# A change to a kernel

A Trainium2 kernel in raw Bass. Each change is traced through the code before it is run; then its result is given, and at the end why.

## The inputs

From the reference program:

~~~python
D_MODEL = 1024
BATCH = 1
SEQ = 256
DEPTH = 2
GRID_W = 64
CTX_LEN = 256
D_FF = 2816
CONV_WIDTH = 31
CONV_PAD = (CONV_WIDTH - 1) // 2
N_Q_HEADS = 16
N_KV_HEADS = 4
HEAD_DIM = 64
WINDOW = 128
BLOCK = 128
ROPE_BASE = 10000.0
NORM_EPS = 1e-6
N_MOD = 9
N_CONV_LAYERS = (DEPTH + 1) // 2
N_ATTN_LAYERS = DEPTH // 2
Q_DIM = N_Q_HEADS * HEAD_DIM
KV_DIM = N_KV_HEADS * HEAD_DIM
N_HEADS = D_MODEL // HEAD_DIM
MOBA_HEADS = N_HEADS // 2
DIL_HEADS = N_HEADS - MOBA_HEADS
MOBA_BLOCK = 256
MOBA_TOPK = 3
MOBA_QCHUNK = 16
DIL_PAIRS = ((128, 1), (512, 4), (2048, 16))
DIL_BLOCK = 128
NSA_HEADS = N_HEADS
NSA_GROUPS = 4
NSA_HPG = NSA_HEADS // NSA_GROUPS
NSA_CMP_LEN = 32
NSA_CMP_STRIDE = 16
NSA_CMP_HIDDEN = 2 * HEAD_DIM
NSA_SEL_BLOCK = 64
NSA_SEL_TOPN = 16
NSA_WINDOW = 512
NSA_WIN_BLOCK = 128
NSA_QCHUNK = 32
NSA_FORCE = 1.0e6
REL_BUCKETS = 32
REL_MAX_DIST = 2048
FFN_HIDDEN = -((-8 * D_MODEL) // (3 * 256)) * 256
PLE_DIM = 256
N_EVEN = (DEPTH + 1) // 2
def setup_inputs(seed=0):
    out = dict(first_inputs(seed))
    for name, value in second_inputs(seed + 1).items():
        if name != "x":
            out[name + "_2"] = value
    return out
def setup_inputs(seed=0):
    import zlib
    import numpy as np
    out = dict(_drawn_inputs(seed))
    spreads = {}
    factors = {'conv_pw1_b': 8.0,
     'conv_dw_b': 5.316,
     'conv_ln_b': 7.179,
     'conv_pw2_b': 4.038,
     'attn_sink': 8.0,
     'norm_mix_2': 8.0,
     'norm_ffn_2': 5.176,
     'norm_ple_2': 200.0,
     'qn_moba_2': 8.0,
     'kn_moba_2': 8.0,
     'qn_dil_2': 8.0,
     'kn_dil_2': 8.0,
     'qn_nsa_2': 8.0,
     'kn_cmp_2': 100.314,
     'kn_slc_2': 8.0,
     'kn_win_2': 8.0,
     'cmp_k_pos_2': 8.0,
     'cmp_k_b1_2': 64.0,
     'cmp_k_b2_2': 187.564,
     'cmp_v_pos_2': 24.371,
     'cmp_v_b1_2': 200.0,
     'cmp_v_b2_2': 64.0}
    for name, (base, spread) in spreads.items():
        noise = np.random.default_rng([zlib.crc32(name.encode()), seed]).standard_normal(out[name].shape)
        drawn = base * np.exp(spread * noise) if base else spread * noise
        out[name] = jnp.asarray(drawn.astype(out[name].dtype))
    for name, factor in factors.items():
        out[name] = (out[name] * factor).astype(out[name].dtype)
    return out
~~~

## The kernel

This version passes the check below. Parts that the changes do not touch are left out, as marked.

~~~python
from contextlib import ExitStack
import numpy as np
import concourse.bass as bass
from concourse import mybir
F32 = mybir.dt.float32
F32R = mybir.dt.float32r
ALU = mybir.AluOpType
ACT = mybir.ActivationFunctionType
AX = mybir.AxisListType
P = 128
D = 1024
DT = D // P
S = 256
# ... lines 14 to 17 left out
SLAB = SLAB_K * SLAB_N
FIRST, SECOND = slice(0, SLAB // 2), slice(SLAB // 2, SLAB)
# ... lines 20 to 94 left out
class Stage:
    def __init__(self, kind, slabs=0, T=S, mod=None, layer=0, ada=0, gate=None, how=None, gain=None, what=None):
        self.kind, self.slabs, self.T, self.mod, self.layer = kind, slabs, T, mod, layer
        self.ada, self.gate, self.how, self.gain, self.what = ada, gate, how, gain, what
        self.late, self.feeds, self.norm, self.both, self.direct = False, None, None, False, False
# ... lines 100 to 106 left out
def place_operands(plan):
    home = 0
    for st in plan:
        if st.kind == "norm":
            home = 0 if st.T == 2 * S and plan[plan.index(st) + 1].kind != "qkv" else 48
        st.home = home
        st.g_home = 80 if st.T == 2 * S else 0
def make_plan():
    st = [Stage("start"), Stage("ada", ada=10)]
    both = 2 * S
    for layer in range(2):
        st += [Stage("mods", mod=0, layer=layer, gate=None if layer else False),
               Stage("norm", T=both, how="mod", mod=0)]
# ... lines 120 to 122 left out
        st += [Stage("mods", mod=1, layer=layer),
               Stage("norm", T=both, how="mod", mod=1)]
        if layer == 1:
            st.insert(-1, Stage("mods", mod=2, layer=1))
        if layer == 0:
            st += [Stage("pw1", 8, T=both), Stage("conv"), Stage("pw2", 4, T=both, mod=1),
                   Stage("mods", mod=2, layer=0, gate=False),
                   Stage("norm", T=both, how="mod", mod=2),
                   Stage("up", 22, T=both, ada=22), Stage("mods", mod=2, layer=0, gate=True),
                   Stage("down", 12, T=both, mod=2)]
        else:
            st += [Stage("qkv", 6), Stage("att", what="window"), Stage("wo", 4, T=S, mod=1),
                   Stage("norm", T=S, how="mod", mod=2)]
            st += ffn_stages(1, S, mod=2)
    st[-1].both = True
    for layer in range(2):
        st += [Stage("norm", T=S, how="gain", gain=VCOL["norm_mix"] + DT * layer)]
        st[-1].both = layer == 0
        if layer == 0:
            st += [Stage("qknorm", 8, gain=VCOL["qk_gain_ab"]), Stage("att", 4, what="ab")]
        else:
            st += [Stage("nsa", len(NSA_ROWS), gain=VCOL["qk_gain_nsa"]), Stage("att", what="nsa")]
        st += [Stage("wo", 4, T=S, mod=None),
               Stage("norm", T=S, how="gain", gain=VCOL["norm_ffn"] + DT * layer)]
        st += ffn_stages(layer, S)
        st.insert(-1, Stage("pleload", layer=layer))
        st += [Stage("pleproj", 1, layer=layer), Stage("norm", T=S, how="gain", gain=VCOL["norm_ple"] + DT * layer),
               Stage("plegate", 4, layer=layer)]
    st += [Stage("end")]
    for i, norm in enumerate(st):
        if norm.kind == "norm" and norm.how == "gain" and st[i + 1].kind in ("up", "plegate"):
            before = [s for s in st[:i] if s.kind in ("down", "wo")][-1]
            norm.late, st[i + 1].late, before.feeds = True, True, norm
            st[i + 1].norm = norm
    for i, norm in enumerate(st):
        if norm.kind == "norm" and st[i - 1].kind == "plegate":
            st[i - 1].next_norm, norm.carried = norm, True
        if norm.kind == "norm" and not norm.late:
# ... lines 161 to 163 left out
            if st[j].kind in ("down", "pw2", "wo"):
                st[j].direct = norm.direct = True
# ... lines 166 to 168 left out
def plan_with_counts():
    at = dict(up=0, rs=0, inv=0, direct=0, add=0, n=0, m=0, u=0, h=0, sq=0, sum=0, std=0, g=0, q=0, att=0, qk=0, gp=0, ple=0)
    plan = make_plan()
    made, before = 0, None
    for st in plan:
        st.made = made
        st.add0, st.up0, st.rs0 = at["add"], at["up"], at["rs"]
        st.n0, st.m0, st.g0, st.q0, st.qk0, st.att0 = at["n"], at["m"], at["g"], at["q"], at["qk"], at["att"]
        st.gp0, st.ple0, st.inv0, st.direct0 = at["gp"], at["ple"], at["inv"], at["direct"]
        st.u0, st.h0, st.sq0, st.sum0, st.std0 = at["u"], at["h"], at["sq"], at["sum"], at["std"]
        at["n"] += st.slabs
        groups = dict(up=22, pw1=8, down=4, pw2=4, wo=4, plegate=4, pleproj=2, conv=2)
        at["m"] += st.slabs if st.kind in ("qkv", "qknorm", "nsa", "att") else groups.get(st.kind, 0)
# ... lines 182 to 187 left out
        elif st.kind == "norm":
            st.items = 2 * DT if (st.how == "mod" and st.T == 2 * S) else DT
            st.shared = st.how == "gain" and not st.late
            if not st.late:
                at["u"] += st.items // 2 if st.shared else st.items
            at["up"] += st.items // 2 if st.shared else 0
            at["rs"] += 0 if st.how == "mod" else 1
            at["inv"] += 0 if st.late else 1
            at["h"] += st.items if st.how != "final" else 0
            made = st.items
# ... lines 198 to 206 left out
        elif st.kind in ("qknorm", "nsa"):
            heads = len(NSA_HEADS) if st.kind == "nsa" else st.slabs
# ... lines 209 to 211 left out
        if st.kind in ("down", "pw2", "wo", "ada"):
            at["sq"] += 4
            at["add"] += 3 if st.direct else 4
            at["direct"] += 1 if st.direct else 0
        if st.kind in ("norm", "conv"):
            st.summed = st.kind == "norm" and before in ("down", "pw2", "wo", "ada")
# ... lines 218 to 221 left out
        if st.kind not in ("mods", "pleload", "pleproj"):
# ... lines 223 to 253 left out
def build(nc, slabs_d, x_d, vec_d, const_d, w2_d, tab_d, hot_d, rope_d, mask_d, p_d, out_d, stop_after=None):
    plan, NS = plan_with_counts()
    if stop_after is not None:
        end = plan[stop_after]
        end.kind = "end"
        plan = plan[:stop_after] + [end]
        NS = plan[-2].n0 + plan[-2].slabs + 2
# ... lines 261 to 263 left out
    with ExitStack() as ctx:
# ... lines 265 to 270 left out
        raw = sb("raw", [P, 2, SLAB])
        whi = sb("whi", [P, 2, SLAB], F32R)
        wlo = sb("wlo", [P, 2, SLAB], F32R)
# ... lines 274 to 359 left out
        hi_half = sem("hi_half")
        hi_ready = sem("hi_ready")
        lo_half = sem("lo_half")
        lo_ready = sem("lo_ready")
# ... lines 364 to 463 left out
        def raw_of(n, cols):
            return raw[:, n % 2, cols]
        def place(st, k):
            return (k // 2, k % 2) if st.items == 2 * DT else (k, 0)
# ... lines 468 to 471 left out
        def turn_bank(st, u):
            if st.what == "ab":
# ... lines 474 to 506 left out
        def _(sp):
# ... lines 508 to 516 left out
            def slab_behind_slab(n, row, i=0):
                sp.wait_ge(lo_ready, n - 1 + 2 * i)
# ... lines 519 to 522 left out
            def ada_behind_slab(a, row, n, i=0):
                sp.wait_ge(lo_ready, n + 1 + 2 * i)
# ... lines 525 to 527 left out
                    slab_behind_slab(first, first + ahead + 2 * i, i)
                    slab_behind_slab(first + 1, first + 1 + ahead + 2 * i, i)
                if (last - first) % 2:
                    slab_behind_slab(last - 1, last - 1 + ahead)
            at = 0
            for st in plan:
                if st.kind != "up" or not st.ada:
                    continue
                n, a, turns = st.n0, st.q0, st.ada // 2
                row = n + a
                if n:
                    slabs_behind(at, n, a)
                    slab_behind_slab(n, row + 1)
                    slab_behind_slab(n + 1, row + 3)
                else:
                    slab_behind_ada(0, row + 1, 0)
                    slab_behind_ada(1, row + 3, 1)
                    for j in range(2):
                        sp.dma_start(ada_raw[:, EXTRA - 2 + j, :], slabs_d[row + 2 * j])\
                            .then_inc(ada_landed[EXTRA - 2 + j], 16)
                    slab_behind_slab(2, row + 5)
                    slab_behind_slab(3, row + 7)
                    n, a, row, turns = n + 2, a + 2, row + 4, turns - 1
                ada_behind_slab(a, row, n)
                with sp.Fori(0, turns - 1) as i:
                    slab_behind_ada(n + 2, row + 5 + 4 * i, a, i)
                    ada_behind_slab(a + 1, row + 2 + 4 * i, n + 1, i)
                    slab_behind_ada(n + 3, row + 7 + 4 * i, a + 1, i)
                    ada_behind_slab(a + 2, row + 4 + 4 * i, n + 2, i)
                at, b, row = n + 2 * turns, a + 2 * turns, row + 4 * turns
                slab_behind_ada(at, row, b - 2)
                ada_behind_slab(b - 1, row - 2, at - 1)
                slab_behind_ada(at + 1, row + 1, b - 1)
                at += 2
            nsa = [st for st in plan if st.kind == "nsa"][0]
            slabs_behind(at, nsa.n0, b)
            for p, row in enumerate(NSA_ROWS):
                slab_behind_slab(nsa.n0 + p, nsa.n0 + row + b)
            slabs_behind(nsa.n0 + nsa.slabs, NS, b + 2)
            x_final(sp, plan[-1])
            sp.dma_start(out_d, x[:, :, 0:S]).then_inc(stored, 16)
            sp.wait_ge(stored, 16)
        @block.gpsimd
        def _(pool):
            nc.gpsimd.memset(eps[:, :], EPS).then_inc(eps_ready, 1)
            nc.gpsimd.memset(tab[:, :], 1.0).then_inc(eps_ready, 1)
            nc.gpsimd.memset(cwin[:, :, :], 0.0).then_inc(eps_ready, 1)
            nc.gpsimd.memset(eps_sq[:, :], EPS * EPS).then_inc(eps_ready, 1)
            pool.sem_inc(acc_free[0], 1)
            pool.sem_inc(acc_free[1], 1)
            pool.sem_inc(qk_done, 2)
            pool.sem_inc(s_free, 4)
            pool.sem_inc(pv_done, 2)
            pool.sem_inc(o_lo, 2)
            pool.sem_inc(pt_ready, 2)
            pool.sem_inc(t_ready, 6)
            pool.sem_inc(g_lo, 1)
            pool.sem_inc(g_prod, 1)
            pool.sem_inc(sq_added, 1)
            pool.wait_ge(eps_ready, 4)
            pool.dma_start(tab[0:32, :], tab_d).then_inc(loaded, 16)
            pool.dma_start(hot[:, :], hot_d).then_inc(loaded, 16)
            pool.wait_ge(lines_ready, 2)
            pool.dma_start(lines_d, lines[:, :]).then_inc(lines_done, 16)
            pool.wait_ge(lines_done, 16)
# ... lines 593 to 598 stand in the diff
                for k in range(1, st.items, 2):
                    if k >= 4:
                        pool.wait_ge(h_ready, st.h0 + k - 3)
                    nc.gpsimd.tensor_tensor(ub[:, k % 4, :], x[:, k, 0:S], rs[:, 0:S], ALU.mult).then_inc(u_pool, 1)
            go, skewed = 0, False
# ... lines 604 to 609 stand in the diff
                    pool.dma_start(skew_d, bass.AP(lines_d.tensor, 0, [[0, P], [1, NH * 768]])).then_inc(skew_done, 16)
                if st.kind == "qkv":
                    go += 1
                    pool.wait_ge(pool_go, go)
                    pool.dma_start(rope[:, :, :], rope_d.rearrange("p (a t) -> p a t", a=4)).then_inc(rope_landed, 16)
                    pool.dma_start(mask[:, :, :], mask_d.rearrange("p (a t) -> p a t", a=2)).then_inc(rope_landed, 16)
                if st.kind in ("qknorm", "nsa"):
                    go += 1
                    pool.wait_ge(pool_go, go)
                    ab = st.kind == "qknorm"
                    if not ab:
                        for kv in range(2):
                            pool.dma_start(mlp[:, kv, :], slabs_d[st.n0 + st.q0 + MLP_ROW + kv])\
                                .then_inc(mlp_landed[kv], 16)
# ... lines 624 to 629 stand in the diff
                        nc.gpsimd.memset(sc[:, :, :], 0.0).then_inc(vm_zero, 1)
                if st.kind == "nsa":
                    pool.wait_ge(vm_zero, 3)
                    pool.wait_ge(cmp_dve, 3)
                    for hl in range(4):
                        pool.dma_start(Vm[32 * hl:32 * hl + NCMP, hl:NH:4, :], vcmp[0:NCMP, :, :])\
                            .then_inc(vm_landed, 16)
                if st.kind == "pleload":
                    if st.layer:
                        pool.wait_ge(p_split, 2 * st.layer)
                    pool.dma_start(ptok[:, :, :], p_d[st.layer]).then_inc(p_landed, 16)
        @block.scalar
        def _(act):
            step = Steps(act, act_step)
            act.dma_start(vec[:, :], vec_d).then_inc(vec_landed, 16)
            act.dma_start(const[:, :], const_d).then_inc(const_landed, 16)
            act.dma_start(w2[:, :], w2_d).then_inc(const_landed, 16)
            def hi(n, i=0, per=0, halves=(0, 1)):
                if n >= NS:
                    return
                act.wait_ge(slab_landed[n % 2], landed(n) + i * (8 * per))
                for half in halves:
                    cols, used, ready = ((FIRST, half_used, hi_half), (SECOND, slab_used, hi_ready))[half]
                    if n >= 2:
                        act.wait_ge(used, n - 1 + i * per)
                    nc.scalar.activation(whi[:, n % 2, cols], raw_of(n, cols), ACT.Copy).then_inc(ready, 1)
            spares = iter(range(32))
            def preload(func):
                at = next(spares)
                nc.scalar.activation(spare[:, at:at + 1], eps[:, :], func)
            def start(st):
                act.wait_ge(vec_landed, 16)
                act.wait_ge(eps_ready, 4)
                nc.scalar.activation(cwin[:, :, 2], vec[:, VCOL["c"]:VCOL["c"] + DT], ACT.Silu).then_inc(c_ready, 1)
                nc.scalar.activation(cwin[:, :, 3], vec[:, VCOL["c_ctx"]:VCOL["c_ctx"] + DT], ACT.Silu)\
                    .then_inc(c_ready, 1)
            def ada_rows(st, p, i=0):
                swap = st.kind == "ada"
                act.wait_ge(ada_used, 2 * p + 2 + 2 * i)
                if p >= 2:
                    act.wait_ge(row_turned, p - (1 if swap else 0) + i)
                nc.scalar.activation(arow[:, p % 2 if swap else 0, :], ada_bank(st, p)[:, 0:SLAB_N], ACT.Copy)\
                    .then_inc(row_ready, 1)
            def squares(st, first, last):
                for c in range(first, last):
                    if c >= 2:
                        act.wait_ge(sum_done, st.sum0 + c - 1)
                    nc.scalar.activation(sq[:, c % 2, 0:st.T], x[:, c, 0:st.T], ACT.Square).then_inc(sq_ready, 1)
            def root(st):
                act.wait_ge(sum_done, st.sum0 + (1 if st.summed else DT))
                if st.late:
                    nc.scalar.activation(rs[:, 0:st.T], sums[:, 0:st.T], ACT.Sqrt, bias=eps[:, 0:1],
                                         scale=1.0 / D).then_inc(std_ready, 1)
                    return
                if st.both:
                    nc.scalar.activation(rs_tok[:, 2:4], tok_sums[:, 2:4, 0], ACT.Sqrt, bias=eps[:, 0:1],
                                         scale=1.0 / (D * ROOT_EPS * ROOT_EPS))
                n = st.T // P
                nc.scalar.activation(rs_tok[:, 0:n], tok_sums[:, 0:n, 0], ACT.Sqrt,
                                     bias=(eps_sq if st.both else eps)[:, 0:1], scale=1.0 / D).then_inc(std_ready, 1)
            def ada(st):
                for p in range(st.ada // 2):
                    if p == 4:
                        root(opening)
                        continue
# ... lines 695 to 738 left out
            def residual(st):
                ks = st.slabs // 4
# ... lines 741 to 756 left out
                def half(i):
                    for c in range(2):
                        for kk in range(ks):
                            if kk == ks - 1 and st.direct:
                                hi(st.n0 + 2 + ks * c + kk, i, 2 * ks, halves=(0,))
                            if kk == ks - 1 and st.direct and (i, c) == (1, 1):
# ... lines 763 to 781 left out
                            hi(st.n0 + 2 + ks * c + kk, i, 2 * ks,
                               halves=(1,) if kk == ks - 1 and st.direct else (0, 1))
# ... lines 784 to 787 left out
            def norm(st):
# ... lines 789 to 801 left out
                if st.direct:
                    hi(st.n0 + 1, halves=(1,))
                if st.shared:
# ... lines 805 to 807 left out
                for k in range(st.items):
                    if not st.shared:
# ... lines 810 to 814 left out
                    c, s = (k // 2, k % 2) if st.items == 2 * DT else (k, 0)
# ... lines 816 to 826 left out
                    if st is opening and k in (2, 3, 6, 8):
                        hi(int(k > 5), halves=((0,) if k in (2, 6) else (1,)))
# ... lines 829 to 919 left out
            def qknorm(st):
                n, m = st.n0, st.m0
                with act.Fori(0, st.slabs // 2) as i:
# ... lines 923 to 1027 left out
            def att(st):
# ... lines 1029 to 1057 left out
                ab = st.what == "ab"
                if ab:
# ... lines 1060 to 1062 left out
                if ab:
# ... lines 1064 to 1066 left out
                for u in range(0, UNITS, 2):
                    if ab and u % 8 == 0 and u:
# ... lines 1069 to 1076 left out
                    if ab and u % 8 in (2, 4):
                        hi(st.n0 + u // 8 + 2, halves=(u % 8 // 4,))
# ... lines 1079 to 1083 left out
                    if st.what == "nsa" and u in (4, 6):
                        hi(st.n0, halves=(u // 6,))
                    if not ab and u in (10, 12):
                        hi(st.n0 + 1, halves=(u // 12,))
# ... lines 1088 to 1116 left out
            run = dict(start=start, ada=ada, up=up, down=residual, pw2=residual, wo=residual, norm=norm, pw1=pw1,
# ... lines 1118 to 1123 left out
        def _(dve):
            step = Steps(dve, dve_step)
            def lo(n, i=0, per=0, halves=(0, 1)):
                if n >= NS:
                    return
                for half in halves:
                    cols, ready, low = ((FIRST, hi_half, lo_half), (SECOND, hi_ready, lo_ready))[half]
                    dve.wait_ge(ready, n + 1 + i * per)
                    nc.vector.tensor_tensor(wlo[:, n % 2, cols], raw_of(n, cols),
                                            whi[:, n % 2, cols].bitcast(F32), ALU.subtract).then_inc(low, 1)
# ... lines 1134 to 1149 left out
                dve.wait_ge(std_ready, st.std0 + 1)
                if st.late:
                    nc.vector.reciprocal(rs[:, 0:st.T], rs[:, 0:st.T]).then_inc(rs_ready, 1)
                else:
                    n = 4 if st.both else st.T // P
                    nc.vector.reciprocal(rs_tok[:, 0:n], rs_tok[:, 0:n]).then_inc(inv_ready, 1)
            def ada(st):
                for g in range(4):
                    dve.wait_ge(sq_ready, st.sq0 + g + 1)
                    dve.wait_ge(sq_added, st.add0 + g + 1)
                    nc.vector.tensor_tensor(prod[:, :, :], prod[:, :, :], sq[:, :, :], ALU.add).then_inc(sq_added, 1)
                inverse(opening)
                mods(plan[2], st.q0 + 8)
                nc.vector.memset(junk[:, :], 0.0).then_inc(mods_read, 1)
            def mods(st, rows=None):
                if st is plan[2] and rows is None:
                    return
                dve.wait_ge(row_turned, (rows or st.q0) // 2)
                gate = st.gate
                first = 24 * st.mod
                def sums_of(dst, tile):
                    M = Mod[:, 144 * st.layer + 2 * tile:144 * st.layer + 2 * tile + 2 * DT]
                    b = VCOL["ada_b"] + 72 * st.layer + tile
                    step.done(nc.vector.tensor_tensor(dst, M.rearrange("p (a b) -> p a b", b=2),
                                                      across(vec[:, b:b + DT], 2, 2), ALU.add))
                if gate is not True:
                    g = VCOL["norm_g"] + DT * (3 * st.layer + st.mod)
                    sums_of(mB[:, st.mod], first)
                    sums_of(mA[:, st.mod], first + DT)
                    step.done(nc.vector.scalar_tensor_tensor(mA[:, st.mod], mA[:, st.mod], 1.0,
                                                             across(vec[:, g:g + DT], 2, 2), ALU.add, ALU.mult))
                if gate is not False:
                    sums_of(mG[:, st.mod], first + 2 * DT)
                    if st.mod != 1:
                        step.done(nc.vector.tensor_scalar(mG[:, st.mod], mG[:, st.mod], 0.5, None, ALU.mult))
            def norm(st):
                if st.late:
                    inverse(st)
                    return
                x_final(dve, st)
                hhi, hlo = operand(st)
                if st is not opening:
                    inverse(st)
                if st.shared:
                    dve.wait_ge(rs_ready, st.rs0 + 1)
                else:
                    dve.wait_ge(rs_spread, st.inv0 + 1)
                def scaled(k):
                    scaled_row(nc.vector, st, k).then_inc(u_ready, 1)
                def low(k):
                    c, s = place(st, k)
                    cols = slice(S * s, S * s + S)
                    dve.wait_ge(h_hi, st.h0 + k + 1)
                    if st.how == "mod":
                        ins = nc.vector.scalar_tensor_tensor(hlo[:, c, cols], ub[:, k % 4, :],
                                                             mB[:, st.mod, c, s:s + 1],
                                                             hhi[:, c, cols].bitcast(F32), ALU.add, ALU.subtract)
                    elif k % 2:
                        ins = nc.vector.scalar_tensor_tensor(hlo[:, c, cols], ub[:, k % 4, :], gain_of(st, c),
                                                             hhi[:, c, cols].bitcast(F32), ALU.mult, ALU.subtract)
                    else:
                        ins = nc.vector.tensor_tensor(hlo[:, c, cols], ub[:, k % 4, :],
                                                      hhi[:, c, cols].bitcast(F32), ALU.subtract)
                    ins.then_inc(h_ready, 1)
                for k in (0, 2) if st.shared else (0, 1, 2):
# ... lines 1215 to 1221 stand in the diff
                    if k + 3 < st.items and (k % 2 or not st.shared):
                        if k:
                            dve.wait_ge(h_ready, st.h0 + k)
# ... lines 1225 to 1230 stand in the diff
                scale = across(rs[:, 0:S], 2)
                ghi, glo = gated_operand(st)
                dve.wait_ge(rs_ready, st.rs0)
                with dve.Fori(0, 11) as i:
                    lo(n + 2, i, 2, (0,))
                    dve.wait_ge(slab_used, n + 1 + 2 * i)
                    nc.vector.tensor_tensor(gate_sb[:, :, 0:S], a, scale, ALU.mult).then_inc(acc_free[m % 2], 1)
                    lo(n + 2, i, 2, (1,))
                    lo(n + 3, i, 2, (0,))
                    dve.wait_ge(slab_used, n + 2 + 2 * i)
                    nc.vector.tensor_tensor(prod[:, :, S:2 * S], b, scale, ALU.mult).then_inc(acc_free[(m + 1) % 2], 1)
                    dve.wait_ge(acc_free[(m + 1) % 2], freed(m + 1) + i)
                    dve.wait_ge(silu_done, st.gp0 + 1 + i)
                    dve.wait_ge(g_lo, st.g0 + 1 + i)
                    nc.vector.tensor_tensor(prod[:, :, 0:S], gate_sb[:, :, S:2 * S], prod[:, :, S:2 * S], ALU.mult)\
                        .then_inc(g_prod, 1)
                    lo(n + 3, i, 2, (1,))
                    dve.wait_ge(g_hi, st.g0 + 1 + i)
                    tiles = bass.ds(2 * i, 2)
                    nc.vector.tensor_tensor(glo[:, tiles, 0:S], prod[:, :, 0:S], ghi[:, tiles, 0:S].bitcast(F32),
                                            ALU.subtract).then_inc(g_lo, 1)
            def up(st):
                if st.late:
                    up_late(st)
                    return
                both = st.ada // 2
                ghi, glo = gated_operand(st)
                for first, count, ada in ((0, both, True), (both, 11 - both, False)):
                    if not count:
                        continue
                    n = st.n0 + 2 * first
                    m = st.m0 + 2 * first
                    T = st.T
                    with dve.Fori(0, count) as i:
                        lo(n + 2, i, 2)
                        lo(n + 3, i, 2, (0,))
                        dve.wait_ge(acc_free[m % 2], freed(m) + i)
                        dve.wait_ge(slab_used, n + 2 + i * 2)
                        dve.wait_ge(g_lo, st.g0 + first + 1 + i)
                        nc.vector.tensor_tensor(prod[:, :, 0:T], gate_sb[:, :, 0:T], acc[:, (m + 1) % 2, :, 0:T],
                                                ALU.mult).then_inc(acc_free[(m + 1) % 2], 1)
                        lo(n + 3, i, 2, (1,))
                        dve.wait_ge(g_hi, st.g0 + first + 1 + i)
                        tiles = bass.ds(2 * first + 2 * i, 2)
                        nc.vector.tensor_tensor(glo[:, tiles, 0:T], prod[:, :, 0:T],
                                                ghi[:, tiles, 0:T].bitcast(F32), ALU.subtract).then_inc(g_lo, 1)
            def residual(st):
                ks = st.slabs // 4
                hhi, hlo = operand(st.feeds or st)
                xf = x[:, :, :].rearrange("p a b -> p (a b)")
                mGf = mG[:, :, :, :].rearrange("p a b c -> p (a b c)")
                wide = 2 * S if st.both else st.T
                dve.wait_ge(g_lo, st.g0 + 1)
                step.done(nc.vector.memset(prod[:, :, 0:wide], 0.0))
                if st.kind == "pw2":
                    b2 = VCOL["pw2_b"]
                    step.done(nc.vector.tensor_tensor(gb[:, :, :], mG[:, 1], across(vec[:, b2:b2 + DT], 2, 2), ALU.mult))
                    for c in range(DT):
                        for s in range(2):
                            ins = nc.vector.tensor_scalar(x[:, c, S * s:S * s + S], x[:, c, S * s:S * s + S],
                                                          gb[:, c, s:s + 1], None, ALU.add)
                    step.done(ins)
                def half(i):
                    for c in range(2):
                        m = st.m0 + c
                        for kk in range(ks):
                            n = st.n0 + ks * c + kk
                            last = st.direct and (i, c, kk) == (1, 1, ks - 1)
                            if kk == ks - 1:
                                if st.direct:
                                    lo(n + 2, i, 2 * ks, halves=(0,))
# ... lines 1302 to 1319 left out
                                if st.feeds:
                                    for t in range(2):
# ... lines 1322 to 1324 left out
                                        nc.vector.scalar_tensor_tensor(
                                            hlo[:, tile, 0:S], x[:, tile, 0:S], vec[:, bass.ds(g + 4 * i, 1)],
                                            hhi[:, tile, 0:S].bitcast(F32), ALU.mult, ALU.subtract)\
# ... lines 1328 to 1332 left out
                            lo(n + 2, i, 2 * ks, halves=(1,) if kk == ks - 1 and st.direct else (0, 1))
# ... lines 1334 to 1349 left out
            def u_low(j):
                e = j - PE_TILES[0]
                dve.wait_ge(u_split, e + 1)
                nc.vector.tensor_tensor(ulo[:, 2 * e:2 * e + 2, :], ub2[:, 2 * j:2 * j + 2, :],
                                        uhi[:, 2 * e:2 * e + 2, :].bitcast(F32), ALU.subtract).then_inc(ulo_ready, 1)
            def pw1(st):
# ... lines 1356 to 1359 left out
                nc.vector.tensor_tensor(tap_lo[:, :], vec[:, w:w + CONV_W * len(PE_TILES)], tap_hi[:, :].bitcast(F32),
                                        ALU.subtract).then_inc(tap_split, 1)
                a, b = st.m0 % 2, (st.m0 + 1) % 2
                for i in range(4):
                    if i:
                        chain(23 * i - 23, 23 * i - 11)
                    lo(st.n0 + 2 + 2 * i)
                    if i:
                        chain(23 * i - 11, 23 * i)
                    if i == 3:
                        u_low(5)
                    dve.wait_ge(acc_free[a], freed(st.m0) + i)
                    dve.wait_ge(slab_used, st.n0 + 2 + 2 * i)
                    for t in range(2):
                        at = VCOL["pw1_b"] + t + 2 * i
                        ins = nc.vector.scalar_tensor_tensor(
                            ub2[:, 2 * t + 4 * i:2 * t + 4 * i + 2, PAD:PAD + S],
                            acc[:, b, t, :].rearrange("p (s t) -> p s t", s=2), vec[:, at:at + 1],
                            gate_sb[:, t, :].rearrange("p (s t) -> p s t", s=2), ALU.add, ALU.mult)
                    ins.then_inc(acc_free[b], 1)
                    lo(st.n0 + 3 + 2 * i)
            def conv(st):
                hhi, hlo = operand(st)
                u_low(6)
                u_low(7)
                chain(69, CHAIN)
                dve.wait_ge(mean_done, 1)
                step.done(nc.vector.tensor_scalar(rs[:, :], B[2][:, :], 1.0 / D, None, ALU.mult))
                for c in range(DT):
                    nc.vector.tensor_tensor(v[:, c, :], v[:, c, :], rs[:, :], ALU.subtract).then_inc(d_ready, 1)
                dve.wait_ge(std_ready, st.std0 + 1)
                step.done(nc.vector.reciprocal(rs[:, :], rs[:, :]))
                def scaled(c):
                    g = VCOL["ln_g"] + c
                    nc.vector.scalar_tensor_tensor(v[:, c, :], v[:, c, :], vec[:, g:g + 1], rs[:, :],
                                                   ALU.mult, ALU.mult).then_inc(u_ready, 1)
                scaled(0)
                scaled(1)
                for c in range(DT):
                    dve.wait_ge(h_hi, st.h0 + c + 1)
                    nc.vector.tensor_tensor(hlo[:, c, :], sq[:, c % 2, :], hhi[:, c, :].bitcast(F32), ALU.subtract)\
                        .then_inc(h_ready, 1)
                    if c + 2 < DT:
                        scaled(c + 2)
            def qkv(st):
                let_pool_load()
                for c in range(6):
                    if c < 5:
                        lo(st.n0 + c + 2)
                    if c == 0:
                        dve.wait_ge(rope_landed, 32)
                        continue
                    j = c - 1
                    t = QK[:, 2 * j:2 * j + 2, :] if j < 4 else kraw[:, :, 0:S]
                    cos, sin = rope[:, 2 * (j // 4), :], rope[:, 2 * (j // 4) + 1, :]
                    tmp = prod[:, 0, :].rearrange("p (a b) -> p a b", a=2)
                    dve.wait_ge(rot_done, j + 1)
                    nc.vector.tensor_tensor(tmp, B[1 + j % 2][:, :].rearrange("p (a b) -> p a b", a=2),
                                            across(sin, 2), ALU.mult).then_inc(rope_done, 1)
                    step.done(nc.vector.tensor_tensor(t, t, across(cos, 2), ALU.mult))
                    dve.wait_ge(rope_done, j + 1)
                    step.done(nc.vector.tensor_tensor(t, t, tmp, ALU.add))
            def qknorm(st):
                let_pool_load()
                n = st.n0
# ... lines 1425 to 1432 stand in the diff
                        tiles = QK[:, bass.ds(2 * c + 4 * i, 2), :]
                        nc.vector.scalar_tensor_tensor(
                            tiles, tiles, vec[:, bass.ds(st.gain + c + 2 * i, 1)],
# ... lines 1436 to 1441 stand in the diff
                st = [s for s in plan if s.kind == "qknorm"][0]
                c, cols = i // 2, slice(S * (i % 2), S * (i % 2) + S)
                dve.wait_ge(std_ready, st.std0 + c + 7)
                step.done(nc.vector.reciprocal(prod[:, c, cols], prod[:, c, cols]))
                g = st.gain + 6 + c
                step.done(nc.vector.scalar_tensor_tensor(QK[:, 12 + i, :], QK[:, 12 + i, :], vec[:, g:g + 1],
                                                         prod[:, c, cols], ALU.mult, ALU.mult))
                if i % 2:
                    nc.vector.memset(junk[:, :], 0.0).then_inc(qk_done, 1)
            def nsa(st):
                n, m = st.n0, st.m0
                let_pool_load()
                def blocks(kv):
                    dve.wait_ge(acc_free[(m + kv) % 2], freed(m + kv))
                    r = craw[:, kv, 0, 0:1]
                    base = [list(r.ap[0])]
                    src = bass.AP(r.tensor, r.offset, base + [[1, 16], [S, NKV], [16, NCMP]])
                    pos = vec[:, VCOL["cmp_pos"] + 16 * kv:VCOL["cmp_pos"] + 16 * kv + 16]
                    pos = bass.AP(pos.tensor, pos.offset, [list(pos.ap[0]), [1, 16], [0, NKV], [0, NCMP]])
                    dst = blk[:, kv].rearrange("p l (t c) -> p l t c", t=NKV)[:, :, :, 0:NCMP]
                    nc.vector.tensor_tensor(dst, src, pos, ALU.add).then_inc(cmp_dve, 1)
                def head_norm(p):
                    h, j = NSA_HEADS.index(p), NSA_ROWS[p]
                    dve.wait_ge(std_ready, st.std0 + h + 1)
                    step.done(nc.vector.reciprocal(prod[:, h % 2, :], prod[:, h % 2, :]))
                    tiles = QK[:, 2 * j:2 * j + 2, :]
                    nc.vector.scalar_tensor_tensor(
                        tiles, tiles, vec[:, st.gain + j:st.gain + j + 1],
                        prod[:, h % 2, :].rearrange("p (a b) -> p a b", a=2), ALU.mult, ALU.mult).then_inc(qk_done, 1)
                lo(n + K0)
                dve.wait_ge(vm_zero, 3)
                blocks(0)
                lo(n + K1)
                blocks(1)
                lo(n + Q0)
                head_norm(K0)
                lo(n + Q1)
                head_norm(K1)
                dve.wait_ge(qk_done, 2 + st.qk0 + 2)
                for j in range(8):
                    g = j % 4
                    ins = nc.vector.tensor_copy(kd[64:P, j, :],
                                                QK[64 * (g % 2):64 * (g % 2) + 64, 8 + 2 * (j // 4) + g // 2, :])
                ins.then_inc(kd_dve, 1)
                lo(n + Q2)
                dve.wait_ge(cmp_pe, 2)
                nc.vector.tensor_tensor(vcmp[:, :, :], B[3][0:16, 0:256].rearrange("p (a b) -> p a b", a=4),
                                        across(w2[0:16, 192:256], 4), ALU.add).then_inc(cmp_dve, 1)
                lo(n + Q3)
                dve.wait_ge(cmp_act, 2)
                step.done(nc.vector.reciprocal(kcr[:, :], kcr[:, :]))
                kf = kcmp[:, :, :].rearrange("p a b -> p (a b)")
                nc.vector.scalar_tensor_tensor(kf, kf, vec[:, VCOL["kn_cmp"]:VCOL["kn_cmp"] + 1], kcr[:, :],
                                               ALU.mult, ALU.mult).then_inc(cmp_dve, 1)
                head_norm(Q0)
                lo(n + GT)
                head_norm(Q1)
                lo(n + V0)
                head_norm(Q2)
                head_norm(Q3)
                lo(n + V1)
                dve.wait_ge(bias_landed, 64)
                for q, ncol, at in ((0, 7, P + 31), (1, NCMP, 31)):
                    pc = Pc[:, q, :, 0:ncol]
                    for par in range(2):
# ... lines 1507 to 1512 left out
                    nc.vector.tensor_tensor(pc, pc, across(cst[:, 0, :], ncol, 2), ALU.subtract).then_inc(cmp_dve, 1)
# ... lines 1514 to 1523 left out
            def att(st):
# ... lines 1525 to 1574 left out
                def out_lo(pair):
                    dve.wait_ge(o_hi, A0 // 4 + pair + 1)
                    nc.vector.tensor_tensor(olo[:, pair, :], out_bank(st, pair)[:, 0:S],
                                            ohi[:, pair, :].bitcast(F32), ALU.subtract).then_inc(o_lo, 1)
# ... lines 1579 to 1582 left out
                for u in range(0, UNITS, 2):
# ... lines 1584 to 1589 left out
                    if st.what == "ab" and 12 <= u < 20:
# ... lines 1591 to 1594 left out
                    if st.what == "ab" and 2 <= u < 10:
                        late_head_norm(u // 2 - 1)
                    if st.what == "ab" and u % 8 in (4, 6):
                        lo(st.n0 + u // 8 + 2, halves=(u % 8 // 6,))
                    if nsa and u in (6, 8):
                        lo(st.n0, halves=(u // 8,))
                    if st.what != "ab" and u in (12, 14):
                        lo(st.n0 + 1, halves=(u // 14,))
                out_lo(DT - 2)
                out_lo(DT - 1)
            def pleload(st):
                phi, plo = ple_operand(st)
                dve.wait_ge(p_split, 2 * st.layer + 1)
                nc.vector.tensor_tensor(plo, ptok[:, :, :], phi.bitcast(F32), ALU.subtract).then_inc(p_split, 1)
            def pleproj(st):
                lo(st.n0 + 2)
            def plegate(st):
                dve.wait_ge(rs_ready, st.rs0)
                for c in range(4):
# ... lines 1614 to 1623 left out
                    lo(n + 2)
            run = dict(start=start, ada=ada, mods=mods, up=up, down=residual, pw2=residual, wo=residual, norm=norm,
# ... lines 1626 to 1631 left out
        def _(pe):
# ... lines 1633 to 1636 left out
            def w_at(n, a, b):
                return whi[:, n % 2, a:b], wlo[:, n % 2, a:b]
            def slab_there(n, i=0, per=0):
                pe.wait_ge(lo_half, n + 1 + i * per)
            def second_half(n, i=0, per=0):
                pe.wait_ge(lo_ready, n + 1 + i * per)
# ... lines 1643 to 1662 left out
            def tokens_of(n, m, op, count, cols=SLAB_N, i=0, per=0, behind_first=None):
                hhi, hlo = op
                for tt in range(count):
# ... lines 1666 to 1669 left out
                    for k in range(SLAB_K):
# ... lines 1671 to 1677 left out
                        nc.tensor.matmul(o, hhi[:, k, ks], whi[:, n % 2, a:a + cols], start=(k == 0), stop=False)
                        nc.tensor.matmul(o, hlo[:, k, ks], whi[:, n % 2, a:a + cols], start=False, stop=False)
                        ins = nc.tensor.matmul(o, hhi[:, k, ks], wlo[:, n % 2, a:a + cols], start=False,
# ... lines 1681 to 1731 left out
            def turned_sums(st):
# ... lines 1733 to 1737 left out
                for c in range(2):
                    ins = token_sums(st, prod, c, c == 0, c == 1 and not st.direct)
                if st.direct:
# ... lines 1741 to 1767 left out
            def norm(st):
# ... lines 1769 to 1789 left out
            def up_late(st):
# ... lines 1791 to 1793 left out
                tiles_of(n, m, operand(st), S, paced=st, mid=st.norm).then_inc(slab_used, 1)
# ... lines 1795 to 1831 left out
            def residual(st):
                ks = st.slabs // 4
# ... lines 1834 to 1900 left out
            def qknorm(st):
                n, m = st.n0, st.m0
                with pe.Fori(0, st.slabs // 2) as i:
# ... lines 1904 to 1990 left out
            def att(st):
                A0 = 32 * st.att0
                win, nsa = st.what == "window", st.what == "nsa"
                ab = st.what == "ab"
                hhi, hlo = operand(st)
                if ab:
# ... lines 1997 to 2012 left out
                def value_step(c, step):
# ... lines 2014 to 2023 left out
                    nc.tensor.matmul(o, hhi[:, k, rows], whi[:, n % 2, a:a + S], start=(step == 0), stop=False)
                    nc.tensor.matmul(o, hlo[:, k, rows], whi[:, n % 2, a:a + S], start=False, stop=False)
                    ins = nc.tensor.matmul(o, hhi[:, k, rows], wlo[:, n % 2, a:a + S], start=False,
# ... lines 2027 to 2031 left out
                def scores(u):
# ... lines 2033 to 2035 left out
                    if ab and u % 8 == 0:
                        pe.wait_ge(qk_done, 2 + st.qk0 - 3 + u // 8)
                    if ab and u == 0:
# ... lines 2039 to 2052 left out
                def turned(u):
                    q = rows_of(u)
                    if not ab and u == 0:
                        x_final(pe, st)
                    pe.wait_ge(p_ready, A0 + u + 1)
                    pe.wait_ge(pt_ready, A0 + u + (2 if ab and u < 26 else 1))
                    if ab and u == 25:
# ... lines 2060 to 2090 left out
                if ab:
# ... lines 2092 to 2094 left out
                for u in range(0, UNITS, 2):
                    if u + 6 < UNITS:
                        scores(u + 6)
                    for v in (u, u + 1):
                        turned(v)
                        if ab and v < 24:
# ... lines 2101 to 2129 left out
            run = dict(start=start, ada=ada, norm=norm, up=up, pw1=pw1, down=residual, pw2=residual, wo=residual,
# ... lines 2131 to 2206 left out
def arrays_of(z):
    z = {k: np.asarray(v) for k, v in z.items()}
# ... lines 2209 to 2211 left out
    out = dict(
        slabs=stream(z), x_in=tok.reshape(2 * S, DT, P).transpose(2, 1, 0), vec=vectors(z),
        const=small_constants(), w2=w2, tab=z["rel_bias_2"], hot=line_tables(), rope=rope_tables(),
        mask=window_mask(), p=z["p_2"][:, 0].reshape(2, S, 2, P).transpose(0, 3, 2, 1))
    return {"in_" + k: np.ascontiguousarray(v, dtype=np.float32) for k, v in out.items()}
def kernel(**inputs):
# ... lines 2218 to 2221 left out
    args = [nc.dram_tensor(k, a.shape, F32, kind="ExternalInput").ap() for k, a in arrays.items()]
# ... lines 2223 to 2226 left out
~~~

## The check

Each version is built for the chip and then run in the instruction-level simulator with its race detector on. The run must end, and the outputs must be finite and agree with the reference within bounds. A version can fail by a data race, a semaphore race, a deadlock, NaN or inf, wrong values, a read of memory that it has not written, or a refusal by the build. The simulator fills memory that was never written with NaN and refuses most reads of bytes that still belong to an earlier tile. The race detector takes semaphore waits and drains, with what follows from them, as order. Queue order serves between TensorE's matmuls and transposes, except in the row-tile case below; on another engine it does not order a compute instruction's write after an earlier compute instruction's read, whatever the distance. It also counts as data races, when nothing orders them, two engines on one PSUM bank and 32-partition quadrant, reads included; two matmuls from different row tiles of one tiling mode into one bank and quadrant; and two Pool instructions in which different Q7 cores both read or both write the same 16 partitions, the cores being counted from each operand's start partition. A wait on an engine's compute instruction covers its earlier compute instructions. Most reads of SBUF or PSUM bytes last written under another tensor's name are refused, padding included.

## Change 1, to the kernel above

~~~diff
--- before.py
+++ after.py
@@ -593,6 +593,12 @@
             def bias_rows(heads, kind):
                 return bass.AP(skew_d.tensor, 384 * (2 * heads.start + kind) + 127,
                                [[2 * NH * 384 - 1, P], [768, len(heads)], [1, S]])
+            def second_low(n):
+                pool.wait_ge(hi_ready, n + 1)
+                pool.wait_ge(lo_half, n + 1)
+                pool.wait_ge(lo_ready, n)
+                nc.gpsimd.tensor_tensor(wlo[:, n % 2, SECOND], raw_of(n, SECOND), whi[:, n % 2, SECOND].bitcast(F32),
+                                        ALU.subtract).then_inc(lo_ready, 1)
             def norm_share(st):
                 x_final(pool, st)
                 pool.wait_ge(rs_ready, st.rs0 + 1)
@@ -604,6 +610,8 @@
             for st in plan:
                 if st.kind == "norm" and st.shared:
                     norm_share(st)
+                if st.kind == "norm" and st.direct and not st.shared:
+                    second_low(st.n0 + 1)
                 if st.kind == "down" and not skewed:
                     skewed = True
                     pool.wait_ge(slab_used, st.n0)
@@ -624,6 +632,9 @@
                     pool.wait_ge(skew_done, 16)
                     pool.dma_start(bt[:, 0:8, :], bias_rows(range(0, 8), 0)).then_inc(bias_landed, 16)
                     pool.dma_start(bt[:, 8:16, :], bias_rows(range(8, 16), 1 if ab else 0)).then_inc(bias_landed, 16)
+                    if ab:
+                        for i in range(st.slabs // 2 - 1):
+                            second_low(st.n0 + 3 + 2 * i)
                     if not ab:
                         nc.gpsimd.memset(Vm[:, :, :], 0.0).then_inc(vm_zero, 1)
                         nc.gpsimd.memset(Pc[:, :, :, :], 0.0).then_inc(vm_zero, 1)
@@ -1215,7 +1226,7 @@
                     scaled(k)
                 for k in range(st.items):
                     low(k)
-                    if st.direct and k == (5 if st.items == 2 * DT else 3):
+                    if st.direct and st.shared and k == 3:
                         lo(st.n0 + 1, halves=(1,))
                     if st is opening and k in (3, 4):
                         lo(0, halves=(k - 3,))
@@ -1225,6 +1236,8 @@
                         scaled(k + 3)
                 if st is opening:
                     lo(1)
+                if st.direct and not st.shared:
+                    dve.wait_ge(lo_ready, st.n0 + 2)
             def up_late(st):
                 n, m = st.n0, st.m0
                 a, b = acc[:, m % 2, :, 0:S], acc[:, (m + 1) % 2, :, 0:S]
@@ -1425,8 +1438,9 @@
                 loops = st.slabs // 2 - 1
                 with dve.Fori(0, loops) as i:
                     step.loop(i, 2)
+                    dve.wait_ge(lo_ready, n + 2 + 2 * i)
                     lo(n + 2, i, 2)
-                    lo(n + 3, i, 2)
+                    lo(n + 3, i, 2, halves=(0,))
                     for c in range(2):
                         dve.wait_ge(std_ready, st.std0 + c + 1 + 2 * i)
                         step.done(nc.vector.reciprocal(prod[:, c, :], prod[:, c, :]))
@@ -1436,6 +1450,7 @@
                             prod[:, c, :].rearrange("p (a b) -> p a b", a=2), ALU.mult, ALU.mult)\
                             .then_inc(qk_done, 1)
                 step.end(2, loops)
+                dve.wait_ge(lo_ready, n + 8)
                 lo(n + 8)
                 lo(n + 9)
             def late_head_norm(i):
~~~

### Trace

1. The hunks in order.
 - Pool gains `second_low(n)`. It waits on `hi_ready`, `lo_half` and `lo_ready`, writes `wlo[:, n % 2, SECOND]` from `raw` and `whi`, and increments `lo_ready`.
 - The Pool stage loop calls `second_low(st.n0 + 1)` in norms that are direct and not shared.
 - Pool in `qknorm` calls it for `st.n0 + 3 + 2 * i`, after the two `bt` DMA starts.
 - DVE `norm` keeps its second half only when direct and shared, at k == 3.
 - DVE `norm` ends with `dve.wait_ge(lo_ready, st.n0 + 2)` in the moved case.
 - DVE `qknorm` waits `lo_ready, n + 2 + 2 * i` and does only half 0 of slab n+3+2i.
 - After that loop DVE waits `lo_ready, n + 8`.

2. Operand legality. All three operands are SBUF: `raw` F32, `whi` bitcast to F32, `wlo` F32R. No PSUM operand reaches Pool. All start at partition 0 with 128 partitions, so every Q7 core keeps its own 16. The sizes match at SLAB/2. Pool already runs a two-input `tensor_tensor`. The F32R output is the dtype DVE writes for the same tensor. The Trainium skill does not say that Pool differs there, which leaves a small doubt. No space is added.

3. Which norms are moved? `shared` is gain and not late, and `direct` is set only under `not norm.late`. The moved norms are therefore the mod norms behind `down`, `pw2` or `wo`. The opening norm has no such producer. A late norm returns early on DVE and is neither direct nor shared on Pool. A shared direct norm has eight items, so k == 3 was its point before too. Each slab's second half is produced exactly once under these conditions.

4. Counts at a direct mod norm, with next slab N = st.n0. The last residual position is i=1, c=1, kk=ks-1. It gives `lo(n + 2, i, 2 * ks, halves=(0,))` for slab N + 1, so `lo_half` reaches N+2. Slab N is already whole, so `lo_ready` is N+1. In the norm ACT runs `hi(st.n0 + 1, halves=(1,))`, which takes `hi_ready` to N+2. Pool waits N+2, N+2 and N+1, which are exactly these values. Its increment gives N+2, and the DVE wait at the end of the norm is N+2.

5. Can DVE and Pool increments of `lo_ready` cross? Pool's wait for N+1 puts its increment behind DVE's. In the moved norm DVE has no `lo` left: `lo(0)` and `lo(1)` are under `st is opening`, and the shared branch is off. DVE's next second half follows its wait for N+2. The increments are a chain, and no wait can be met by two different ones.

6. Buffer order. Pool overwrites the second half of slot (N+1)%2, last read by TensorE for slab N-1. ACT waits `slab_used` >= N before writing `whi`, and Pool waits on ACT's `hi_ready`, so those matmuls have finished. The raw bytes landed before ACT read them, through `slab_landed`. The previous `wlo` writer's increment is below N+1. The later raw load of N+3 is `slab_behind_slab`, with wait value (N+3)-1 = N+2, which is Pool's completion. A later `whi` write for N+3 waits `slab_used` N+2, behind TensorE's wait on `lo_ready` N+2 in `second_half`. DVE's first-half writes are disjoint from SECOND.

7. `qknorm` trips with n = st.n0, slabs 8, loops 3. At i=0 DVE waits n+2; the shared norm supplied slab n+1. Whole slab n+2 gives `lo_ready` n+3, and half 0 of slab n+3 gives `lo_half` n+4. Pool `second_low(n+3)` waits `hi_ready` n+4, `lo_half` n+4 and `lo_ready` n+3, then makes n+4. At i=1 DVE waits n+4, makes n+5 and half n+6, and Pool makes n+6. At i=2 DVE waits n+6, makes n+7 and half n+8, and Pool makes n+8. After the loop DVE waits n+8, then does slabs n+8 and n+9. Pool's range is also 3, so the counts close.

8. Does Pool race with itself? Slabs n+3, n+5 and n+7 share a slot. Before the second write Pool waits `lo_ready` n+5, which DVE makes only after waiting for n+4, Pool's own increment. That is a semaphore order, as the Trainium skill's GPSIMD reference wants where consecutive Pool instructions could depend on one another. Cores also match, since all start at partition 0.

9. Did some reader use the old `lo_ready` to cover other DVE work? In `qknorm` Pool's increment follows `lo_half` n+4+2i. DVE issues that at the point where the old second half stood, so the same earlier DVE work is covered. In the norm, the old increment came after `low(5)` or `low(3)`, and the new one may come before any `low`. The `hlo` and `ub` writes carry `h_ready` and `u_ready` of their own, counted by k. SP's use is the raw slot, checked above. TensorE's norm body is left out, but the per-tile `h_ready` increments are the printed signal for the operand. No printed consumer needs the lost cover.

10. Could Pool be stuck while DVE waits for it? Ahead of the first moved norm Pool has `lines_ready` 2, `lines_done`, and at the first `down` `wait_ge(slab_used, st.n0)`, then the skew DMA. The slab count is met by TensorE entering `down`, before the norm. The producer of `lines_ready` is left out, so that point stays unseen. At `qkv` Pool waits `pool_go`, which `let_pool_load()` serves at DVE's `qkv` start, after the moved norm is closed. The next moved norm, behind `wo`, finds Pool free after two DMA starts.

11. A cycle in `qknorm`? Pool reaches its calls after `pool_go`, given at DVE's `qknorm` start, and `skew_done`, a DMA started much earlier. Its waits need ACT's split and DVE's half 0. Formerly DVE itself waited for `hi_ready` n+4+2i before its reciprocals; now that wait is on Pool and DVE goes on earlier. DVE's next trip wants only what it used to finish itself. ACT and TensorE see the same counts, so no edge closes a loop. After its three calls Pool goes on to later stages; the `vm_zero` memsets are under `not ab`.

12. Forecast. The riskiest access is Pool's write of `wlo` SECOND with an increment on a semaphore shared with DVE. It is closed by `pool.wait_ge(lo_ready, n)` on one side and by DVE's waits for N+2, n+2+2i and n+8 on the other. What remains is the left-out `lines_ready` producer and the F32R output on Pool. The printed lines point to a pass.

Verdict before the run: it passes the check (chance of passing: 87 in 100).

### Result

The version passed the check.

## Why change 1 passed

A near version failed with a data race:

~~~text
RaceCondition: Single-core race (core 0)
WRITE(raw) without proper synchronization with prior op READ(raw) which is DVE instruction #1126, but this WRITE is only synchronized with DVE instructions through #1125. The current op is SDMA packets on HWDGE queue of SP (qSPDynamicHW) engines 0,1,2,3,4,5,6,7,8,9,10,11,12,13,14,15 (#236 on engine 0).
Prior Instruction I-4964 : DVE TensorTensor wait:S[hi_half]>=R[DVE_tmp_4961] out=[dt.float32r@wlo_set+2048:[[4096, 128], [1, 1024]]] in=[dt.float32@raw_set+2048:[[4096, 128], [1, 1024]], dt.float32@whi_set+2048:[[4096, 128], [1, 1024]]] op=AluOpType.subtract  update:S[lo_half]++1
[cut]
~~~

From that version to this one:

~~~diff
--- before.py
+++ after.py
@@ -596,4 +596,5 @@
             def second_low(n):
                 pool.wait_ge(hi_ready, n + 1)
+                pool.wait_ge(lo_half, n + 1)
                 pool.wait_ge(lo_ready, n)
                 nc.gpsimd.tensor_tensor(wlo[:, n % 2, SECOND], raw_of(n, SECOND), whi[:, n % 2, SECOND].bitcast(F32),
~~~

The easiest place to break was the reload of `raw`. The one wait printed in SP's `slab_behind_slab` is on `lo_ready`, before a DMA overwrites a whole slot. While DVE did both halves, its second-half increment came after its own first-half read, so that one wait covered both. Now Pool makes this increment, and without a wait on `lo_half` it can do so while DVE still reads the FIRST half.

`pool.wait_ge(lo_half, n + 1)` restores the order: DVE's subtract on FIRST, then `lo_half`, then Pool's subtract, then `lo_ready`, then the load. Pool's `lo_ready` wait for n cannot do it. DVE makes that value with the slab before and issues the first half of slab n afterwards.

The near version lacks only this line. Its message names a DVE read of `raw_set+2048` for 1024 elements with `update:S[lo_half]++1`, the first half of slot 1. It is unordered with an SP DMA's WRITE(raw), which is synchronized only through #1125, one short of #1126. The register in its `hi_half` wait suggests a looped call, which fits `qknorm`; the direct `residual` compares `i` with a plain 1, so its last call looks unrolled. The message does not name the pair's stage. The rule comes from the message and the check: the write needs a semaphore path behind the earlier read.

On a chip. No chip run of this version is shown, and a pass in the simulator leaves that open.

The trace in hindsight. The forecast was right. Step 9 comes nearest to deciding it: "Pool's increment follows `lo_half` n+4+2i", so earlier DVE work stays covered. Step 6 is false in one general claim: where the moved norm stands before an `up` with `ada`, slab N+3 is loaded by `slab_behind_ada`, and the `lo_ready` wait for N+2 is that of the `ada_behind_slab(a + 1, ..., n + 1)` ahead of it on SP. The order it concludes still holds. Step 6 also tests the reload only against Pool's completion, and never names DVE's FIRST-half read of the same slot. Step 12 ranks the `wlo` write and the shared `lo_ready` highest, whereas the near failure was on `raw`, held by the `lo_half` wait. The counts in steps 4 and 7 recompute: N+2, and n+4, n+6, n+8. Step 10 rests on left-out lines for the `lines_ready` producer and for a `down` ahead of the first moved norm; step 4 rests on others for the skipped last half. The result settles, for the checker, the F32R output doubt of steps 2 and 12 and the `lines_ready` doubt.

To carry over. When one half of a split job moves to another engine but its semaphore still licenses reuse of the whole buffer, check that the new incrementer waits for the other half's reader, and not just for the previous count.
